# A change to a kernel

A Trainium2 kernel in Tile. Each change is traced through the code before it is run; then its result is given, and at the end why.

## The inputs

From the reference program:

~~~python
D_MODEL = 2048
BATCH = 1
SEQ = 256
DEPTH = 1
CHUNK = 64
D_MIX = D_MODEL
D_A = D_MIX // 2
D_B = D_MIX - D_A
GROUP_DIM = 64
N_GROUPS_A = D_A // GROUP_DIM
N_GROUPS_B = D_B // GROUP_DIM
CONV_A_WIDTH = 3
CONV_B_WIDTH = 31
D_IN = 3 * D_A + 2 * D_B
D_FF = 4 * D_MODEL
EPS = 1e-6
HEAD_DIM = 128
H_A = 4
H_B = 6
H_C = 6
N_HEADS = H_A + H_B + H_C
H_SOFT = H_B + H_C
MIX_WIDTH = N_HEADS * HEAD_DIM
N_BRANCH = 3
D_FF_2 = -(-(8 * D_MODEL) // (3 * 256)) * 256
Q_BLOCK = 128
MOBA_BLOCK = 256
MOBA_TOPK = 3
MOBA_Q_CHUNK = 32
DILATIONS = ((128, 1), (512, 4), (2048, 16))
BAND_BLOCK = 128
N_BUCKETS = 32
MAX_DISTANCE = 2048
RMS_EPS = 1e-6
NEG_INF = -1e30
_drawn_inputs = setup_inputs
def setup_inputs(seed=0):
    out = dict(first_inputs(seed))
    for name, value in second_inputs(seed + 1).items():
        if name != "x":
            out[name + "_2"] = value
    return out
def setup_inputs(seed=0):
    import zlib
    import numpy as np
    out = dict(_drawn_inputs(seed))
    spreads = {}
    factors = {'ln_b_gain': 5.358,
     'ln_b_bias': 6.458,
     'mix_post_gain': 3.519,
     'mlp_pre_gain': 4.043,
     'mlp_post_gain': 4.452,
     'g_mix_2': 8.0,
     'q_gain_2': 8.0,
     'k_gain_2': 8.0,
     'g_ffn_2': 6.31}
    for name, (base, spread) in spreads.items():
        noise = np.random.default_rng([zlib.crc32(name.encode()), seed]).standard_normal(out[name].shape)
        drawn = base * np.exp(spread * noise) if base else spread * noise
        out[name] = __import__('jax').numpy.asarray(drawn.astype(out[name].dtype))
    for name, factor in factors.items():
        out[name] = (out[name] * factor).astype(out[name].dtype)
    return out
~~~

## The kernel

This version passes the check below. Lines that stand in the diff are not repeated here, as marked.

~~~python
import math
import numpy as np
import concourse.bass as bass
import concourse.tile as tile
from concourse import mybir
from concourse.masks import make_identity
F32 = mybir.dt.float32
FR = mybir.dt.float32r
AF = mybir.ActivationFunctionType
ALU = mybir.AluOpType
AX = mybir.AxisListType
PSUM = bass.MemoryType.PSUM
P = 128
D = 2048
S = 256
NT = 2
C = 512
NC4 = 4
D_FF = 8192
D_FF2 = 5632
EPS = 1e-6
NEG = -1e30
SCALE = 128.0 ** -0.5
BVEC = 384
# ... lines 25 to 31 stand in the diff
    stp = tc.tile_pool(name="stp", bufs=N_STAGE)
    rp = tc.tile_pool(name="rp", bufs=N_RING)
    ap = tc.tile_pool(name="ap", bufs=N_A4)
    tp_ = tc.tile_pool(name="tp", bufs=2)
    sp = tc.tile_pool(name="sp", bufs=8)
    pa = tc.tile_pool(name="pa", bufs=4, space=PSUM)
# ... lines 38 to 44 stand in the diff
        return ap.tile(list(shape), dt, tag="a4", name=name)
    def t5(name, tag="t5", bufs=None, cols=C):
        return tmp.tile([P, cols], F32, tag=tag, name=name, **({"bufs": bufs} if bufs else {}))
    def sm(name, n=1):
        return sp.tile([P, 8], F32, tag="sm", name=name, bufs=24)[:, :n]
    def psa(name):
# ... lines 51 to 113 stand in the diff
                    base=0, channel_multiplier=1)
    past = cp.tile([P, 384], F32, name="past")
    G.memset(past, 1.0)
    G.affine_select(out=past[:, 0:256], in_=past[:, 0:256], pattern=[[1, 256]], compare_op=ALU.is_gt,
                    fill=0.0, base=0, channel_multiplier=-1)
    G.affine_select(out=past[:, 256:384], in_=past[:, 256:384], pattern=[[1, 128]], compare_op=ALU.is_gt,
                    fill=0.0, base=0, channel_multiplier=-1)
# ... lines 121 to 139 stand in the diff
        rs = sm(f"rs_{name}", n)
        G.tensor_tensor(rs, ms, nhalf[:, :n], ALU.pow)
        return rs
    def total(cols, n, name):
        s = sm(f"tot_{name}")
        V.tensor_reduce(s, cols[:, :n], AX.X, ALU.add)
        return s
    def sumsq(src, acc, name):
        junk = t5(f"junk_{name}", tag="junk", bufs=1)
        A.activation(junk, src, AF.Square, accum_out=acc)
    def transp(src, name):
        ps = pst(f"tp_{name}")
        for i in range(4):
            T.transpose(ps[:, i * P:(i + 1) * P], src[:, i * P:(i + 1) * P], ident)
        return ps.rearrange("p (c t) -> p c t", c=4)
# ... lines 155 to 178 stand in the diff
                "(k p) c -> p k c", p=P))
# ... lines 180 to 195 stand in the diff
                for i in range(2):
# ... lines 197 to 203 stand in the diff
                ws = {g: load(g) for g in gs}
                for t in range(NT):
                    for g in gs:
# ... lines 207 to 213 stand in the diff
            t = a4(f"{name}_row{i}", shape=(P, 2, C))
            nc.gpsimd.dma_start(t, a[name][0, 1024 * i:1024 * (i + 1)].rearrange(
# ... lines 216 to 270 stand in the diff
            A.copy(cvT[i][:, :, t * P:(t + 1) * P], tps)
            if t == 1:
                acc = a4(f"ca{i}")
                ca[i] = acc
                for s in range(3):
                    for ct in range(4):
                        c8 = 4 * i + ct
                        wc = cT[:, C_CA + (2 - s) * 8 + c8:C_CA + (2 - s) * 8 + c8 + 1]
                        if s == 0:
                            V.tensor_scalar(acc[:, ct, :], cvT[i][:, ct, :], wc, None, ALU.mult)
# ... lines 281 to 410 stand in the diff
    acc = [a4(f"acc{n}", shape=(P, NT, C)) for n in range(NC4)]
    for p in range(1, 8):
        up(2 * p)
# ... lines 414 to 506 stand in the diff
            pr = t5(f"pr{i}{hh}", tag="s0", cols=384)
            st = sm(f"st{i}{hh}", 6)
            parts = ((slice(0, P), slice(P, S)), (slice(P, 384), slice(0, S)))
# ... lines 510 to 516 stand in the diff
            rd = sm(f"rd{i}{hh}", 2)
# ... lines 518 to 560 stand in the diff
                m = mg[n][:, t, :]
                if b == 0:
                    V.tensor_tensor(m, ps, gt[n, b][:, t, :], ALU.mult)
                else:
# ... lines 565 to 624 stand in the diff
        pair(2 * p)
        pair(2 * p + 1)
        down2(2 * p - 2, 2 * p)
# ... lines 628 to 633 stand in the diff
    df = np.maximum(d, 1).astype(f)
    large = 16 + (np.log(df / f(16)) / f(math.log(2048 / 16)) * f(16)).astype(np.int32)
    return np.where(d < 16, d, np.minimum(large, 31))
def _constants():
    d = 255 - np.arange(BVEC)
    b = _bucket(d)
    oh = np.zeros((34, BVEC), np.float32)
    ok = d >= 0
    oh[b[ok], np.nonzero(ok)[0]] = 1.0
    cnt = (d <= 128).astype(int) + (d % 4 == 0) + (d % 16 == 0)
    cnt = np.where(ok, cnt, 0)
    oh[32] = np.where(ok, 0.0, NEG)
    oh[33] = np.where(cnt > 0, np.log(np.maximum(cnt, 1)), NEG)
    rows = np.zeros((2, 12), np.float32)
    rows[0, :6] = 1.0
    rows[1, 6:] = 1.0
    return oh, rows
_INS = ['x', 'mix_pre_gain', 'w_in', 'conv_a_w', 'conv_b_w', 'conv_b_bias', 'ln_b_gain', 'ln_b_bias',
        'w_out', 'mix_post_gain', 'mlp_pre_gain', 'w_up', 'w_down', 'mlp_post_gain', 'g_mix_2', 'w_in_2',
        'q_gain_2', 'k_gain_2', 'w_branch_2', 'w_out_2', 'g_ffn_2', 'w_gu_2', 'w_down_2', 'rel_bias_2']
def kernel(**inputs):
    import concourse.bacc as bacc
    from concourse.bass_utils import run_bass_kernel_spmd
    nc = bacc.Bacc("TRN2", target_bir_lowering=False, num_devices=1)
    feed = {n: np.ascontiguousarray(inputs[n]) for n in _INS}
    feed["onehot"], feed["head_rows"] = _constants()
    arrays, aps = {}, {}
    for n, arr in feed.items():
        arrays[f"in_{n}_dram"] = arr
        aps[n] = nc.dram_tensor(f"in_{n}_dram", arr.shape, mybir.dt.from_np(arr.dtype), kind="ExternalInput").ap()
    aps["out"] = nc.dram_tensor("out_0_dram", (1, S, D), F32, kind="ExternalOutput").ap()
    with tile.TileContext(nc) as tc:
        tile_two_blocks(tc, aps)
    r = run_bass_kernel_spmd(nc, [arrays], core_ids=[0])
    return r.results[0]["out_0_dram"]
~~~

## The check

Each version is built for the chip and then run in the instruction-level simulator with its race detector on. The run must end, and the outputs must be finite and agree with the reference within bounds. A version can fail by a data race, a semaphore race, a deadlock, NaN or inf, wrong values, a read of memory that it has not written, or a refusal by the build. The simulator fills memory that was never written with NaN and refuses most reads of bytes that still belong to an earlier tile. Tile gives a tile its slot at its first write; tiles of one tag take their slots in the order in which the code first writes them, while other ready work may be reordered; a deadlock over slots is found when the kernel is built.

## Change 1, to the kernel above

~~~diff
--- before.py
+++ after.py
@@ -25,7 +25,10 @@
 N_RING = 7
 N_STAGE = 5
 N_A4 = 24
-BG_RATE = 1.0
+LAT = 3500.0
+CONV_PACE = 640.0
+POOL = (2, 5)
+EDGE = (1, 3, 5)
 def tile_two_blocks(tc, a):
     nc = tc.nc
     cp = tc.tile_pool(name="cp", bufs=1)
@@ -38,7 +41,8 @@
     pt = tc.tile_pool(name="pt", bufs=4, space=PSUM)
     dp = tc.tile_pool(name="dp", bufs=1, space=bass.MemoryType.DRAM)
     with cp as cp, stp as stp, rp as rp, ap as ap, tp_ as tp_, sp as sp, pa as pa, pt as pt, dp as dp:
-        _body(tc, nc, a, cp, stp, rp, ap, tp_, sp, pa, pt, dp)
+        with tc.manual_schedule(engines={mybir.EngineType.PE}):
+            _body(tc, nc, a, cp, stp, rp, ap, tp_, sp, pa, pt, dp)
 def _body(tc, nc, a, cp, stp, rp, ap, tmp, sp, pa, pt, dp):
     V, A, G, T = nc.vector, nc.scalar, nc.gpsimd, nc.tensor
     def a4(name, dt=F32, shape=(P, 4, S)):
@@ -51,63 +55,80 @@
         return pa.tile([P, C], F32, tag="acc", name=name)
     def pst(name):
         return pt.tile([P, C], F32, tag="pt", name=name)
-    queue = []
-    def bg(budget):
-        while queue and budget > 0:
+    clock = [0.0]
+    tasks = []
+    class Task:
+        def __init__(self, gen, delay=0.0):
+            self.gen, self.due, self.over = gen, clock[0] + delay, False
+        def step(self):
             try:
-                budget -= next(queue[0])
+                self.due = clock[0] + (next(self.gen) or 0.0)
             except StopIteration:
-                queue.pop(0)
-    def drain(gen=None):
-        while queue and (gen is None or gen in queue):
-            try:
-                next(queue[0])
-            except StopIteration:
-                queue.pop(0)
-    h = []
-    for n in range(NC4):
-        t = a4(f"x{n}", shape=(P, NT, C))
-        for tk in range(NT):
-            nc.scalar.dma_start(t[:, tk, :], a["x"][0, tk * P:(tk + 1) * P, n * C:(n + 1) * C])
-        h.append(t)
+                self.over = True
+    def spawn(gen, delay=0.0):
+        t = Task(gen, delay)
+        tasks.append(t)
+        if delay == 0:
+            run_due()
+        return t
+    def run_due():
+        for t in list(tasks):
+            while not t.over and t.due <= clock[0]:
+                t.step()
+        tasks[:] = [t for t in tasks if not t.over]
+    def advance(ns):
+        clock[0] += ns
+        run_due()
+    def need(cond):
+        while not cond():
+            live = [t for t in tasks if not t.over]
+            assert live
+            min(live, key=lambda t: t.due).step()
+        tasks[:] = [t for t in tasks if not t.over]
+    class Act:
+        def __init__(self, name):
+            self.name, self.tiles, self.done = name, None, set()
+        def part(self, tk):
+            if self.tiles is None:
+                self.tiles = (a4(f"{self.name}_hi", FR), a4(f"{self.name}_lo", FR))
+            sl = slice(tk * P, (tk + 1) * P)
+            return [x[:, :, sl] for x in self.tiles]
+        def full(self):
+            self.part(0)
+            return self.tiles
     ident = cp.tile([P, P], F32, name="ident")
     make_identity(nc, ident)
-    rows0 = tmp.tile([64, P], F32, tag="s0", name="rows0")
-    for i, nm in enumerate(("mix_pre_gain", "mlp_pre_gain", "g_mix_2", "g_ffn_2")):
+    gT = cp.tile([P, 64], F32, name="gT")
+    G_PRE, G_MLP, G_MIX2, G_FFN2 = 0, 16, 32, 48
+    C_BB, C_LG, C_LB, C_CA, C_QG, C_KG = 0, 8, 16, 24, 48, 60
+    rows_p = tmp.tile([16, P], F32, tag="s2", name="rows_p")
+    nc.scalar.dma_start(rows_p, a["mix_pre_gain"].rearrange("o (c p) -> (o c) p", p=P))
+    h = [a4(f"x{n}", shape=(P, NT, C)) for n in range(NC4)]
+    def load_x(n):
+        nc.sync.dma_start(h[n], a["x"][0, :, n * C:(n + 1) * C].rearrange("(t p) c -> p t c", p=P))
+    load_x(0)
+    nhalf = cp.tile([P, 8], F32, name="nhalf")
+    V.memset(nhalf, -0.5)
+    ps = pst("psg")
+    T.transpose(ps[:, :16], rows_p, ident[:16, :16])
+    V.tensor_copy(gT[:, 0:16], ps[:, :16])
+    rows0 = tmp.tile([48, P], F32, tag="s0", name="rows0")
+    for i, nm in enumerate(("mlp_pre_gain", "g_mix_2", "g_ffn_2")):
         nc.gpsimd.dma_start(rows0[16 * i:16 * i + 16, :], a[nm].rearrange("o (c p) -> (o c) p", p=P))
-    gT = cp.tile([P, 64], F32, name="gT")
-    ps = pst("psg0")
-    T.transpose(ps[:, :64], rows0, ident[:64, :64])
-    V.tensor_copy(gT, ps[:, :64])
-    G_PRE, G_MLP, G_MIX2, G_FFN2 = 0, 16, 32, 48
     rows1 = tmp.tile([72, P], F32, tag="s1", name="rows1")
-    r = 0
-    for nm in ("conv_b_bias", "ln_b_gain", "ln_b_bias"):
-        nc.gpsimd.dma_start(rows1[r:r + 8, :], a[nm].rearrange("o (c p) -> (o c) p", p=P))
-        r += 8
+    for i, nm in enumerate(("conv_b_bias", "ln_b_gain", "ln_b_bias")):
+        nc.gpsimd.dma_start(rows1[8 * i:8 * i + 8, :], a[nm].rearrange("o (c p) -> (o c) p", p=P))
     nc.gpsimd.dma_start(rows1[24:48, :], a["conv_a_w"].rearrange("o k (c p) -> (o k c) p", p=P))
     nc.gpsimd.dma_start(rows1[48:60, :], a["q_gain_2"][0])
     nc.gpsimd.dma_start(rows1[60:72, :], a["k_gain_2"][0])
-    cT = cp.tile([P, 72], F32, name="cT")
-    ps = pst("psg1")
-    T.transpose(ps[:, :72], rows1, ident[:72, :72])
-    V.tensor_copy(cT, ps[:, :72])
-    C_BB, C_LG, C_LB, C_CA, C_QG, C_KG = 0, 8, 16, 24, 48, 60
     rows2 = tmp.tile([124, 2, P], F32, tag="s2", name="rows2")
     cbw = a["conv_b_w"].rearrange("o k (c p) -> (o k c) p", p=P)
     for i in range(2):
         nc.gpsimd.dma_start(rows2[:, i, :], cbw[124 * i:124 * i + 124, :])
-    wbT = cp.tile([P, 248], F32, name="wbT")
-    ps = pst("psg2")
-    for i in range(2):
-        T.transpose(ps[:, 124 * i:124 * i + 124], rows2[:, i, :], ident[:124, :124])
-    V.tensor_copy(wbT, ps[:, :248])
+    cT = cp.tile([P, 72], F32, name="cT")
+    wbT = t5("wbT", tag="tb", cols=S)
     ones = cp.tile([P, P], F32, name="ones")
     G.memset(ones, 1.0)
-    eps_c = cp.tile([P, 4], F32, name="eps_c")
-    nhalf = cp.tile([P, 8], F32, name="nhalf")
-    G.memset(nhalf, -0.5)
-    G.memset(eps_c, EPS)
     stri = cp.tile([P, P], F32, name="stri")
     G.memset(stri, 1.0)
     G.affine_select(out=stri, in_=stri, pattern=[[-1, P]], compare_op=ALU.is_gt, fill=0.0,
@@ -121,19 +142,29 @@
     relc = cp.tile([34, 12], F32, name="relc")
     nc.gpsimd.dma_start(relc[0:32, :], a["rel_bias_2"])
     nc.gpsimd.dma_start(relc[32:34, :], a["head_rows"])
-    onehot = t5("onehot")
+    onehot = t5("onehot", tag="ev", bufs=3)
     nc.gpsimd.dma_start(onehot[0:34, :BVEC], a["onehot"])
     bias_dram = dp.tile([12, BVEC], F32, name="bias_dram")
-    ps = pst("psb")
-    T.matmul(ps[:12, :BVEC], relc, onehot[:34, :BVEC], start=True, stop=True)
-    bvec = t5("bvec", tag="t5b")
-    V.tensor_copy(bvec[:12, :BVEC], ps[:12, :BVEC])
-    nc.gpsimd.dma_start(bias_dram, bvec[:12, :BVEC])
-    skew = []
-    for i in range(12):
-        sk = dp.tile([P, BVEC], F32, name=f"skew{i}")
-        nc.gpsimd.dma_start(sk, bias_dram[i].partition_broadcast(P))
-        skew.append(sk)
+    skew = [dp.tile([P, BVEC], F32, name=f"skew{i}") for i in range(12)]
+    def constants():
+        ps = pst("psg0")
+        T.transpose(ps[:, :48], rows0, ident[:48, :48])
+        V.tensor_copy(gT[:, 16:64], ps[:, :48])
+        ps = pst("psg1")
+        T.transpose(ps[:, :72], rows1, ident[:72, :72])
+        V.tensor_copy(cT, ps[:, :72])
+        ps = pst("psg2")
+        for i in range(2):
+            T.transpose(ps[:, 124 * i:124 * i + 124], rows2[:, i, :], ident[:124, :124])
+        V.tensor_copy(wbT[:, :248], ps[:, :248])
+        ps = pst("psb")
+        T.matmul(ps[:12, :BVEC], relc, onehot[:34, :BVEC], start=True, stop=True)
+        bvec = t5("bvec")
+        V.tensor_copy(bvec[:12, :BVEC], ps[:12, :BVEC])
+        nc.gpsimd.dma_start(bias_dram, bvec[:12, :BVEC])
+        for i in range(12):
+            nc.gpsimd.dma_start(skew[i], bias_dram[i].partition_broadcast(P))
+        yield 0
     def rstd(ssq, n, width, name):
         ms = sm(f"ms_{name}", n)
         V.tensor_scalar(ms, ssq, 1.0 / width, EPS, ALU.mult, ALU.add)
@@ -155,24 +186,21 @@
     def split(src, hi, lo):
         A.copy(hi, src)
         V.tensor_tensor(lo, src, hi.bitcast(F32), ALU.subtract)
-    def gained(src, goff, n, tk, hi, lo, name):
+    def gained(src, goff, n, tk, act, name):
         tps = transp(src, name)
         m = tmp.tile([P, 4, P], F32, tag="gm", name=f"gm_{name}", bufs=2)
         g = gT[:, goff + 4 * n:goff + 4 * n + 4]
         V.tensor_tensor(m, tps, g.unsqueeze(2).to_broadcast([P, 4, P]), ALU.mult)
-        sl = slice(tk * P, (tk + 1) * P)
-        split(m, hi[:, :, sl], lo[:, :, sl])
-    def lhs(hi, lo):
-        return [(hi[i // 4][:, i % 4, :], lo[i // 4][:, i % 4, :]) for i in range(4 * len(hi))]
-    def hl(name):
-        return a4(f"{name}_hi", FR), a4(f"{name}_lo", FR)
+        split(m, *act.part(tk))
+        act.done.add(tk)
+    def lhs(acts):
+        return [(x, i) for x in acts for i in range(4)]
     jobs = [0]
-    def job(w, r0, c0, act, evac, stagger=False, rate=None):
+    def job(w, r0, c0, act, evac, stagger=False, pool=()):
         j = jobs[0]
         jobs[0] += 1
         K = len(act)
         pss = [psa(f"acc_{j}_{t}") for t in range(NT)]
-        ws = []
         def load(g):
             st = stp.tile([P, 2, C], F32, tag="st", name=f"st_{j}_{g}")
             nc.sync.dma_start(st, w[r0 + 2 * P * g:r0 + 2 * P * (g + 1), c0:c0 + C].rearrange(
@@ -180,16 +208,19 @@
             wh = rp.tile([P, 2, C], FR, tag="wh", name=f"wh_{j}_{g}")
             wl = rp.tile([P, 2, C], FR, tag="wl", name=f"wl_{j}_{g}")
             A.copy(wh, st)
-            V.tensor_tensor(wl, st, wh.bitcast(F32), ALU.subtract)
-            bg(rate if rate is not None else 1400)
+            (G if g in pool else V).tensor_tensor(wl, st, wh.bitcast(F32), ALU.subtract)
             return wh, wl
         def mm(t, k, wh, wl):
-            hi, lo = act[k]
+            x, c = act[k]
+            if t not in x.done:
+                need(lambda: t in x.done)
+            hi, lo = x.tiles
             sl = slice(t * P, (t + 1) * P)
             i = k % 2
-            T.matmul(pss[t], hi[:, sl], wh[:, i, :], start=(k == 0), stop=False)
-            T.matmul(pss[t], hi[:, sl], wl[:, i, :], start=False, stop=False)
-            T.matmul(pss[t], lo[:, sl], wh[:, i, :], start=False, stop=(k == K - 1))
+            T.matmul(pss[t], hi[:, c, sl], wh[:, i, :], start=(k == 0), stop=False)
+            T.matmul(pss[t], hi[:, c, sl], wl[:, i, :], start=False, stop=False)
+            T.matmul(pss[t], lo[:, c, sl], wh[:, i, :], start=False, stop=(k == K - 1))
+            advance(640.0)
         if not stagger:
             for g in range(K // 2):
                 wh, wl = load(g)
@@ -197,7 +228,7 @@
                     for t in range(NT):
                         mm(t, 2 * g + i, wh, wl)
             for t in range(NT):
-                evac(t, pss[t])
+                spawn(evac(t, pss[t]))
         else:
             for b0 in range(0, K // 2, 4):
                 gs = range(b0, min(b0 + 4, K // 2))
@@ -207,7 +238,7 @@
                         for i in range(2):
                             mm(t, 2 * g + i, *ws[g])
                     if gs[-1] == K // 2 - 1:
-                        evac(t, pss[t])
+                        spawn(evac(t, pss[t]))
     def gain_rows(name):
         out = []
         for i in range(2):
@@ -216,55 +247,79 @@
                 "(b c) -> b c", b=2).partition_broadcast(P))
             out.append(t)
         return [out[n // 2][:, n % 2, :] for n in range(NC4)]
-    xhl = [hl(f"xT{n}") for n in range(NC4)]
-    rs1 = []
-    for tk in range(NT):
-        ssq = sm(f"ssq_x{tk}", 4)
-        for n in range(NC4):
-            gained(h[n][:, tk, :], G_PRE, n, tk, *xhl[n], f"x{tk}{n}")
-            sumsq(h[n][:, tk, :], ssq[:, n:n + 1], f"x{tk}{n}")
-        rs1.append(rstd(total(ssq, 4, f"x{tk}"), 1, D, f"x{tk}"))
-    xact = lhs([t[0] for t in xhl], [t[1] for t in xhl])
+    xacts = [Act(f"xT{n}") for n in range(NC4)]
+    rs1 = [None, None]
+    def first(n):
+        if n > 0:
+            load_x(n)
+            yield 3000
+        for tk in range(NT):
+            gained(h[n][:, tk, :], G_PRE, n, tk, xacts[n], f"x{tk}{n}")
+    def stats():
+        for tk in range(NT):
+            ssq = sm(f"ssq_x{tk}", 4)
+            for n in range(NC4):
+                sumsq(h[n][:, tk, :], ssq[:, n:n + 1], f"x{tk}{n}")
+            rs1[tk] = rstd(total(ssq, 4, f"x{tk}"), 1, D, f"x{tk}")
+            yield 1500
+    for n in range(NC4):
+        tasks.append(Task(first(n), max(0.0, 5200.0 * (n - 1) + 100)))
+    tasks.append(Task(stats(), 15000.0))
+    tasks.append(Task(constants(), 19000.0))
+    xact = lhs(xacts)
     w_in = a["w_in"][0]
     keep = {}
     uT, cb, cvT, ca = {}, {}, {}, {}
-    yhl = {}
-    def ev_scaled(key, tag):
+    ya = [Act(f"ya{i}") for i in range(2)]
+    yb = [Act(f"yb{i}") for i in range(2)]
+    conv_ready = set()
+    def ev_scaled(key):
         def f(t, ps):
-            o = t5(f"{key}_{t}", tag=tag, bufs=2)
+            o = t5(f"{key}_{t}", tag="hold", bufs=2)
             A.activation(o, ps, AF.Copy, scale=rs1[t])
             keep[key, t] = o
+            yield 0
         return f
     def ev_gate(i):
         def f(t, ps):
             sg = t5(f"sg_{i}_{t}", tag="t5")
             A.activation(sg, ps, AF.Sigmoid, scale=rs1[t])
-            g = t5(f"g_{i}_{t}", tag="t5b")
+            g = t5(f"g_{i}_{t}", tag="ev", bufs=3)
             V.tensor_tensor(g, keep["val", t], sg, ALU.mult)
+            yield LAT
             tps = transp(g, f"g{i}{t}")
             if t == 0:
                 uT[i] = a4(f"uT{i}")
             A.copy(uT[i][:, :, t * P:(t + 1) * P], tps)
+            if t == 1:
+                conv_ready.add(i)
         return f
-    def conv_b(i):
-        u = uT[i]
-        acc = a4(f"cb{i}")
-        cb[i] = acc
-        for s in range(31):
-            for ct in range(4):
-                c8 = 4 * i + ct
-                wcol = wbT[:, (30 - s) * 8 + c8:(30 - s) * 8 + c8 + 1]
-                if s == 0:
-                    V.tensor_scalar(acc[:, ct, :], u[:, ct, :], wcol, cT[:, C_BB + c8:C_BB + c8 + 1],
-                                    ALU.mult, ALU.add)
-                else:
-                    V.scalar_tensor_tensor(acc[:, ct, s:], u[:, ct, :S - s], wcol, acc[:, ct, s:],
-                                           ALU.mult, ALU.add)
-                yield 400
+    def conv_b():
+        for i in range(2):
+            while i not in conv_ready:
+                yield 1500
+            u = [pst(f"u{i}{j}").rearrange("p (c t) -> p c t", c=2) for j in range(2)]
+            for j in range(2):
+                A.copy(u[j], uT[i][:, 2 * j:2 * j + 2, :])
+            acc = a4(f"cb{i}")
+            cb[i] = acc
+            for s in range(31):
+                for ct in range(4):
+                    c8 = 4 * i + ct
+                    wcol = wbT[:, (30 - s) * 8 + c8:(30 - s) * 8 + c8 + 1]
+                    if s == 0:
+                        V.tensor_scalar(acc[:, ct, :], u[ct // 2][:, ct % 2, :], wcol,
+                                        cT[:, C_BB + c8:C_BB + c8 + 1], ALU.mult, ALU.add)
+                    else:
+                        V.scalar_tensor_tensor(acc[:, ct, s:], u[ct // 2][:, ct % 2, :S - s], wcol,
+                                               acc[:, ct, s:], ALU.mult, ALU.add)
+                    yield CONV_PACE
+        yield from norm_b()
     def ev_v(i):
         def f(t, ps):
-            cv = t5(f"cv_{i}_{t}", tag="t5")
+            cv = t5(f"cv_{i}_{t}", tag="ev", bufs=3)
             V.scalar_tensor_tensor(cv, ps, rs1[t], keep["c", t], ALU.mult, ALU.mult)
+            yield LAT
             tps = transp(cv, f"cv{i}{t}")
             if t == 0:
                 cvT[i] = a4(f"cvT{i}")
@@ -281,130 +336,135 @@
                         else:
                             V.scalar_tensor_tensor(acc[:, ct, s:], cvT[i][:, ct, :S - s], wc,
                                                    acc[:, ct, s:], ALU.mult, ALU.add)
+                    yield 2500
         return f
     def ev_b(i):
         def f(t, ps):
-            b = t5(f"b_{i}_{t}", tag="t5")
+            b = t5(f"b_{i}_{t}", tag="ev", bufs=3)
             A.activation(b, ps, AF.Copy, scale=rs1[t])
+            yield LAT
             tps = transp(b, f"b{i}{t}")
-            sl = slice(t * P, (t + 1) * P)
             y = tmp.tile([P, 4, P], F32, tag="gm", name=f"ya_{i}_{t}", bufs=2)
-            V.tensor_tensor(y, tps, ca[i][:, :, sl], ALU.mult)
-            if t == 0:
-                yhl[i] = hl(f"ya{i}")
-            split(y, yhl[i][0][:, :, sl], yhl[i][1][:, :, sl])
+            V.tensor_tensor(y, tps, ca[i][:, :, t * P:(t + 1) * P], ALU.mult)
+            split(y, *ya[i].part(t))
+            ya[i].done.add(t)
         return f
-    for i in range(2):
-        job(w_in, 0, 3072 + C * i, xact, ev_scaled("val", "hold"))
-        job(w_in, 0, 4096 + C * i, xact, ev_gate(i))
-        queue.append(conv_b(i))
-    for i in range(2):
-        job(w_in, 0, 1024 + C * i, xact, ev_scaled("c", "hold"))
-        job(w_in, 0, 2048 + C * i, xact, ev_v(i))
-    for i in range(2):
-        job(w_in, 0, C * i, xact, ev_b(i))
+    def to_columns(cols, name):
+        ps = pst(name)
+        for t in range(NT):
+            dg = t5(f"dg_{name}{t}", tag="tb", cols=P)
+            V.tensor_scalar(dg, ident, cols[:, t:t + 1], None, ALU.mult)
+            T.matmul(ps[:, t * P:(t + 1) * P], ones, dg, start=True, stop=True)
+        return ps
+    def channel_sum(src, ps, i):
+        for t in range(NT):
+            for ct in range(4):
+                T.matmul(ps[:, t * 8 + 4 * i + ct:t * 8 + 4 * i + ct + 1], src[:, ct, t * P:(t + 1) * P],
+                         ones[:, 0:1], start=True, stop=True)
     def norm_b():
-        mu = pst("mu")
-        for c8 in range(8):
-            T.matmul(mu[:, :S], ones, cb[c8 // 4][:, c8 % 4, :], start=(c8 == 0), stop=(c8 == 7))
-        mus = t5("mus", tag="t5", cols=S)
-        A.activation(mus, mu[:, :S], AF.Copy, scale=1.0 / 1024)
-        yield 0
+        yield 1000
+        mp = pst("mu")
+        for i in range(2):
+            channel_sum(cb[i], mp, i)
+        mu = sm("mu", 2)
+        V.tensor_reduce(mu, mp[:, :16].rearrange("p (t c) -> p t c", t=2), AX.X, ALU.add)
+        V.tensor_scalar(mu, mu, 1.0 / 1024, None, ALU.mult)
+        yield 1000
+        mT = to_columns(mu, "muT")
+        for i in range(2):
+            V.tensor_tensor(cb[i], cb[i], mT[:, :S].unsqueeze(1).to_broadcast([P, 4, S]), ALU.subtract)
+        sq = []
+        for i in range(2):
+            sq.append(a4(f"sqb{i}"))
+            A.activation(sq[i], cb[i], AF.Square)
+        yield 4500
         var = pst("var")
         for i in range(2):
-            V.tensor_tensor(cb[i], cb[i], mus.unsqueeze(1).to_broadcast([P, 4, S]), ALU.subtract)
-            yield 1200
-        for i in range(2):
-            sq = a4(f"sqb{i}")
-            A.activation(sq, cb[i], AF.Square)
-            for t in range(NT):
-                for ct in range(4):
-                    T.matmul(var[:, t * 8 + 4 * i + ct:t * 8 + 4 * i + ct + 1], sq[:, ct, t * P:(t + 1) * P],
-                             ones[:, 0:1], start=True, stop=True)
-            yield 500
+            channel_sum(sq[i], var, i)
         vs = sm("vs", 2)
         V.tensor_reduce(vs, var[:, :16].rearrange("p (t c) -> p t c", t=2), AX.X, ALU.add)
         rs = rstd(vs, 2, 1024, "lnb")
-        rT = pst("rT")
-        for t in range(NT):
-            dg = t5(f"dg{t}", tag="t5", cols=P)
-            V.tensor_scalar(dg, ident, rs[:, t:t + 1], None, ALU.mult)
-            T.matmul(rT[:, t * P:(t + 1) * P], ones, dg, start=True, stop=True)
-        yield 500
-        rTs = t5("rTs", tag="t5", cols=S)
-        A.copy(rTs, rT[:, :S])
+        yield 2500
+        rT = to_columns(rs, "rT")
         for i in range(2):
-            V.tensor_tensor(cb[i], cb[i], rTs.unsqueeze(1).to_broadcast([P, 4, S]), ALU.mult)
-            yield 1200
-        for i in range(2):
+            V.tensor_tensor(cb[i], cb[i], rT[:, :S].unsqueeze(1).to_broadcast([P, 4, S]), ALU.mult)
             for ct in range(4):
                 c8 = 4 * i + ct
                 A.activation(cb[i][:, ct, :], cb[i][:, ct, :], AF.Silu, bias=cT[:, C_LB + c8:C_LB + c8 + 1],
                              scale=cT[:, C_LG + c8:C_LG + c8 + 1])
-            yhl[2 + i] = hl(f"yb{i}")
-            split(cb[i], *yhl[2 + i])
-            yield 1200
-    queue.append(norm_b())
+            split(cb[i], *yb[i].full())
+            yb[i].done.update((0, 1))
+            yield 2500
+    for i in range(2):
+        job(w_in, 0, 3072 + C * i, xact, ev_scaled("val"), pool=POOL if i else ())
+        job(w_in, 0, 4096 + C * i, xact, ev_gate(i), pool=POOL if i else ())
+        if i == 0:
+            spawn(conv_b())
+    for i in range(2):
+        job(w_in, 0, 1024 + C * i, xact, ev_scaled("c"), pool=POOL)
+        job(w_in, 0, 2048 + C * i, xact, ev_v(i), pool=POOL)
+    for i in range(2):
+        job(w_in, 0, C * i, xact, ev_b(i), pool=POOL)
     w_out = a["w_out"][0]
     grow = gain_rows("mix_post_gain")
     o = [a4(f"o{n}", shape=(P, NT, C)) for n in range(NC4)]
     for n in range(NC4):
         def ev(t, ps, n=n):
             A.copy(o[n][:, t, :], ps)
-        job(w_out, 0, C * n, lhs(*zip(yhl[0], yhl[1])), ev)
-    drain()
+            yield 0
+        job(w_out, 0, C * n, lhs(ya), ev, pool=POOL)
     def post_norm(acc, grows, goff, name):
-        nhl = [hl(f"{name}T{n}") for n in range(NC4)]
+        nact = [Act(f"{name}T{n}") for n in range(NC4)]
         rs_next = [None, None]
         ssq_o = [sm(f"ssqo_{name}{t}", 4) for t in range(NT)]
-        def finish(tk):
-            ro = rstd(total(ssq_o[tk], 4, f"o_{name}{tk}"), 1, D, f"o_{name}{tk}")
-            ssq = sm(f"ssq_{name}{tk}", 4)
-            for n in range(NC4):
-                u = t5(f"u_{name}{tk}{n}", tag="t5")
-                V.scalar_tensor_tensor(u, acc[n][:, tk, :], ro, grows[n], ALU.mult, ALU.mult)
-                V.tensor_tensor(h[n][:, tk, :], h[n][:, tk, :], u, ALU.add)
-                gained(h[n][:, tk, :], goff, n, tk, *nhl[n], f"{name}{tk}{n}")
-                sumsq(h[n][:, tk, :], ssq[:, n:n + 1], f"{name}{tk}{n}")
-            rs_next[tk] = rstd(total(ssq, 4, f"{name}{tk}"), 1, D, f"{name}{tk}")
         def ev(n):
             def f(t, ps):
-                V.tensor_tensor(acc[n][:, t, :], acc[n][:, t, :], ps, ALU.add)
-                sumsq(acc[n][:, t, :], ssq_o[t][:, n:n + 1], f"o_{name}{t}{n}")
-                if n == NC4 - 1:
-                    finish(t)
+                av = acc[n][:, t, :]
+                V.tensor_tensor(av, av, ps, ALU.add)
+                sumsq(av, ssq_o[t][:, n:n + 1], f"o_{name}{t}{n}")
+                if n < NC4 - 1:
+                    V.tensor_tensor(av, av, grows[n], ALU.mult)
+                    return
+                ro = rstd(total(ssq_o[t], 4, f"o_{name}{t}"), 1, D, f"o_{name}{t}")
+                ssq = sm(f"ssq_{name}{t}", 4)
+                for m in range(NC4):
+                    hv = h[m][:, t, :]
+                    if m == NC4 - 1:
+                        V.tensor_tensor(av, av, grows[n], ALU.mult)
+                    V.scalar_tensor_tensor(hv, acc[m][:, t, :], ro, hv, ALU.mult, ALU.add)
+                    yield 3500 if m == 0 else 1900
+                    gained(hv, goff, m, t, nact[m], f"{name}{t}{m}")
+                for m in range(NC4):
+                    sumsq(h[m][:, t, :], ssq[:, m:m + 1], f"{name}{t}{m}")
+                rs_next[t] = rstd(total(ssq, 4, f"{name}{t}"), 1, D, f"{name}{t}")
             return f
-        return nhl, rs_next, ev
-    nhl, rs2, ev = post_norm(o, grow, G_MLP, "m")
-    yb = lhs(*zip(yhl[2], yhl[3]))
+        return nact, rs_next, ev
+    mact, rs2, ev = post_norm(o, grow, G_MLP, "m")
     for n in range(NC4):
-        job(w_out, 1024, C * n, yb, ev(n), stagger=(n == NC4 - 1))
-    mact = lhs(*zip(*nhl))
+        job(w_out, 1024, C * n, lhs(yb), ev(n), stagger=(n == NC4 - 1))
+    mact = lhs(mact)
     w_up, w_down = a["w_up"][0], a["w_down"][0]
-    acc = None
-    grow = None
-    zhl = {}
+    zact = [Act(f"zT{f}") for f in range(16)]
     def up(f):
         def ev(t, ps):
             rl = t5(f"rl{f}_{t}", tag="t5")
             A.activation(rl, ps, AF.Relu, scale=rs2[t])
-            z = t5(f"z{f}_{t}", tag="t5b")
+            z = t5(f"z{f}_{t}", tag="ev", bufs=3)
             A.activation(z, rl, AF.Square)
+            yield LAT
             tps = transp(z, f"z{f}{t}")
-            if t == 0:
-                zhl[f] = hl(f"zT{f}")
-            sl = slice(t * P, (t + 1) * P)
-            split(tps, zhl[f][0][:, :, sl], zhl[f][1][:, :, sl])
-        job(w_up, 0, C * f, mact, ev, stagger=(f == 0))
+            split(tps, *zact[f].part(t))
+            zact[f].done.add(t)
+        job(w_up, 0, C * f, mact, ev, stagger=(f == 0), pool=EDGE if f == 0 else ())
     def down(p, ev_last=None):
-        act = lhs(*zip(zhl[2 * p], zhl[2 * p + 1]))
         for n in range(NC4):
             def ev(t, ps, n=n):
                 if p == 0:
                     A.copy(acc[n][:, t, :], ps)
                 else:
                     V.tensor_tensor(acc[n][:, t, :], acc[n][:, t, :], ps, ALU.add)
-            job(w_down, 1024 * p, C * n, act, ev_last(n) if ev_last else ev,
+                yield 0
+            job(w_down, 1024 * p, C * n, lhs(zact[2 * p:2 * p + 2]), ev_last(n) if ev_last else ev,
                 stagger=(ev_last is not None and n == NC4 - 1))
     up(0)
     up(1)
@@ -414,93 +474,104 @@
         up(2 * p + 1)
         down(p - 1)
     grow = gain_rows("mlp_post_gain")
-    nhl, rs3, ev = post_norm(acc, grow, G_MIX2, "p")
+    hact, rs3, ev = post_norm(acc, grow, G_MIX2, "p")
     down(7, ev)
-    hact = lhs(*zip(*nhl))
+    hact = lhs(hact)
     h_dram = dp.tile([P, NC4, NT, C], F32, name="h_dram")
-    for n in range(NC4):
-        nc.gpsimd.dma_start(h_dram[:, n], h[n])
+    def spill():
+        for n in range(NC4):
+            nc.gpsimd.dma_start(h_dram[:, n], h[n])
+        yield 0
     w_in2 = a["w_in_2"][0]
-    qT, kT, vv, ohl = {}, {}, {}, {}
+    qT, kT, vv = {}, {}, {}
+    oact = [Act(f"oT{i}") for i in range(4)]
+    heads_done = [0] * 4
     def ev_qk(store, i, goff, nm):
         def f(t, ps):
-            raw = t5(f"{nm}{i}_{t}", tag="t5")
+            raw = t5(f"{nm}{i}_{t}", tag="ev" if i == 0 else "t5", bufs=3 if i == 0 else 2)
             A.activation(raw, ps, AF.Copy, scale=rs3[t])
-            if t == 0:
-                store[i] = a4(f"{nm}T{i}")
-            dst = store[i][:, :, t * P:(t + 1) * P]
             if i == 0:
-                A.copy(dst, transp(raw, f"{nm}{i}{t}"))
+                yield LAT
+                tps = transp(raw, f"{nm}{i}{t}")
+                if t == 0:
+                    store[i] = a4(f"{nm}T{i}")
+                A.copy(store[i][:, :, t * P:(t + 1) * P], tps)
                 return
-            sq = t5(f"{nm}sq{i}_{t}", tag="t5b")
+            sq = t5(f"{nm}sq{i}_{t}", tag="junk", bufs=1)
             A.activation(sq, raw, AF.Square)
             ss = sm(f"{nm}ss{i}{t}", 4)
             V.tensor_reduce(ss, sq.rearrange("p (h d) -> p h d", h=4), AX.X, ALU.add)
             rq = rstd(ss, 4, P, f"{nm}{i}{t}")
-            qn = t5(f"{nm}n{i}_{t}", tag="t5b")
+            qn = t5(f"{nm}n{i}_{t}", tag="ev", bufs=3)
             V.tensor_tensor(qn.rearrange("p (h d) -> p h d", h=4), raw.rearrange("p (h d) -> p h d", h=4),
                             rq.unsqueeze(2).to_broadcast([P, 4, P]), ALU.mult)
+            yield 2 * LAT
             tps = transp(qn, f"{nm}{i}{t}")
+            if t == 0:
+                store[i] = a4(f"{nm}T{i}")
             g = cT[:, goff + 4 * (i - 1):goff + 4 * i]
-            V.tensor_tensor(dst, tps, g.unsqueeze(2).to_broadcast([P, 4, P]), ALU.mult)
+            V.tensor_tensor(store[i][:, :, t * P:(t + 1) * P], tps, g.unsqueeze(2).to_broadcast([P, 4, P]),
+                            ALU.mult)
         return f
     def ev_v2(i):
         def f(t, ps):
             if t == 0:
                 vv[i] = a4(f"v{i}", shape=(P, NT, C))
             A.activation(vv[i][:, t, :], ps, AF.Copy, scale=rs3[t])
+            if t == 1:
+                att = stick if i == 0 else soft
+                tasks.append(Task(att(i, (0, 1)), 1000.0))
+                tasks.append(Task(att(i, (2, 3)), 3500.0))
+            yield 0
         return f
-    def finish_head(i, hh, ops_, lo_slice=None):
-        split(ops_, ohl[i][0][:, hh, :], ohl[i][1][:, hh, :])
     def pv(i, hh, pT, ops_):
         v = vv[i]
         hs = slice(hh * P, (hh + 1) * P)
         T.matmul(ops_[:, 0:S], v[:, 0, hs], pT[:, 0:S], start=True, stop=False)
         T.matmul(ops_[:, P:S], v[:, 1, hs], pT[:, S:S + P], start=False, stop=True)
-    def stick(i):
-        ohl[i] = hl(f"oT{i}")
-        for hh in range(4):
+        hi, lo = oact[i].full()
+        split(ops_[:, :S], hi[:, hh, :], lo[:, hh, :])
+        heads_done[i] += 1
+        if heads_done[i] == 4:
+            oact[i].done.update((0, 1))
+    def stick(i, heads):
+        for hh in heads:
             q, k = qT[i][:, hh, :], kT[i][:, hh, :]
             zp = pst(f"z_s{hh}")
             T.matmul(zp[:, 0:S], k[:, 0:P], q, start=True, stop=True)
             T.matmul(zp[:, S:384], k[:, P:S], q[:, P:S], start=True, stop=True)
             z = t5(f"zs{hh}", tag="s2", cols=384)
             A.activation(z, zp[:, :384], AF.Copy, scale=SCALE)
-            yield 0
             e = t5(f"e{hh}", tag="s1", cols=384)
             V.scalar_tensor_tensor(e, z, -1.0, z, ALU.mult, ALU.min)
             A.activation(e, e, AF.Exp)
             A.activation(e, e, AF.Ln, bias=1.0)
-            yield 700
             lb = t5(f"lb{hh}", tag="s0", cols=384)
             V.scalar_tensor_tensor(lb, z, 0.0, e, ALU.min, ALU.subtract)
-            yield 700
             l1 = t5(f"l1{hh}", tag="s1", cols=384)
             V.tensor_tensor(l1, lb, z, ALU.subtract)
             V.tensor_tensor(l1, l1, past, ALU.mult)
-            yield 1000
+            yield 7000
             af = pst(f"af{hh}")
             T.matmul(af[:, 0:S], stri, l1[:, 0:S], start=True, stop=False)
             T.matmul(af[:, P:S], ones, l1[:, S:384], start=False, stop=True)
             T.matmul(af[:, S:384], stri, l1[:, S:384], start=True, stop=True)
-            yield 0
             V.tensor_tensor(lb, lb, af[:, :384], ALU.add)
             w = t5(f"w{hh}", tag="s2", cols=384)
             A.activation(w, lb, AF.Exp)
             V.tensor_tensor(w, w, past, ALU.mult)
-            yield 1000
+            yield 5000
             op = pst(f"op_s{hh}")
             pv(i, hh, w, op)
-            finish_head(i, hh, op[:, :S])
-            yield 700
-    def soft(i):
-        ohl[i] = hl(f"oT{i}")
-        for hh in range(4):
+            yield 1500
+    def soft(i, heads):
+        for hh in heads:
             head = 4 * i + hh - 4
             q, k = qT[i][:, hh, :], kT[i][:, hh, :]
             tb = t5(f"tb{i}{hh}", tag="tb", cols=S)
             nc.gpsimd.dma_start(tb, bass.AP(tensor=skew[head].tensor, offset=skew[head].offset + 127,
                                             ap=[[BVEC - 1, P], [1, S]]))
+            yield 2500
             lp = pst(f"lp{i}{hh}")
             T.matmul(lp[:, 0:P], q[:, 0:P], k[:, 0:P], start=True, stop=True)
             T.matmul(lp[:, P:384], q[:, P:S], k, start=True, stop=True)
@@ -510,7 +581,6 @@
             for t, (cs, bs) in enumerate(parts):
                 V.scalar_tensor_tensor(pr[:, cs], lp[:, cs], SCALE, tb[:, bs], ALU.mult, ALU.add)
                 V.tensor_reduce(st[:, t:t + 1], pr[:, cs], AX.X, ALU.max)
-                yield 900
             V.tensor_scalar(st[:, 2:4], st[:, 0:2], -1.0, None, ALU.mult)
             for t, (cs, bs) in enumerate(parts):
                 A.activation(pr[:, cs], pr[:, cs], AF.Exp, bias=st[:, 2 + t:3 + t], accum_out=st[:, 4 + t:5 + t])
@@ -518,43 +588,43 @@
             V.reciprocal(rd, st[:, 4:6])
             for t, (cs, bs) in enumerate(parts):
                 V.tensor_scalar(pr[:, cs], pr[:, cs], rd[:, t:t + 1], None, ALU.mult)
-            yield 700
+            yield 6500
             pp = pst(f"pp{i}{hh}")
             T.transpose(pp[:, 0:P], pr[:, 0:P], ident)
             T.transpose(pp[:, P:S], pr[:, P:S], ident)
             T.transpose(pp[:, S:384], pr[:, S:384], ident)
             pT = t5(f"pT{i}{hh}", tag="s1", cols=384)
             A.copy(pT, pp[:, :384])
-            yield 0
+            yield LAT
             op = pst(f"op{i}{hh}")
             pv(i, hh, pT, op)
-            finish_head(i, hh, op[:, :S])
-            yield 700
+            yield 0
     for i in range(4):
-        job(w_in2, 0, C * i, hact, ev_qk(qT, i, C_QG, "q"), stagger=(i == 0))
+        job(w_in2, 0, C * i, hact, ev_qk(qT, i, C_QG, "q"), stagger=(i == 0), pool=EDGE if i == 0 else ())
+        if i == 0:
+            spawn(spill())
         job(w_in2, 0, 2048 + C * i, hact, ev_qk(kT, i, C_KG, "k"))
         job(w_in2, 0, 4096 + C * i, hact, ev_v2(i))
-        queue.append(stick(i) if i == 0 else soft(i))
     w_br, w_out2 = a["w_branch_2"][0], a["w_out_2"][0]
-    mhl = {}
-    gt = {}
+    mgact = [Act(f"mT{n}") for n in range(NC4)]
+    gt, mg = {}, {}
     def gates(n):
         for b in range(3):
-            gt[n, b] = a4(f"gate{n}{b}", shape=(P, NT, C))
             def ev(t, ps, b=b):
+                if t == 0:
+                    gt[n, b] = a4(f"gate{n}{b}", shape=(P, NT, C))
                 A.activation(gt[n, b][:, t, :], ps, AF.Sigmoid, scale=rs3[t])
+                yield 0
             job(w_in2, 0, 6144 + 2048 * b + C * n, hact, ev)
-    mg = {}
+    def merge_out(n, t):
+        tps = transp(mg[n][:, t, :], f"mg{n}{t}")
+        split(tps, *mgact[n].part(t))
+        mgact[n].done.add(t)
     def fin(n):
         for t in range(NT):
-            tps = transp(mg[n][:, t, :], f"mg{n}{t}")
-            if t == 0:
-                mhl[n] = hl(f"mT{n}")
-            sl = slice(t * P, (t + 1) * P)
-            split(tps, mhl[n][0][:, :, sl], mhl[n][1][:, :, sl])
-            yield 700
+            merge_out(n, t)
+            yield 2500
     def branches(n):
-        oact = lhs(*zip(*[ohl[i] for i in range(4)]))
         mg[n] = a4(f"mg{n}", shape=(P, NT, C))
         for b, (k0, k1) in enumerate(((0, 4), (4, 10), (10, 16))):
             def ev(t, ps, b=b):
@@ -565,60 +635,59 @@
                     u = t5(f"mu{n}{t}{b}", tag="t5")
                     V.tensor_tensor(u, ps, gt[n, b][:, t, :], ALU.mult)
                     V.tensor_tensor(m, m, u, ALU.add)
-            job(w_br, P * k0, C * n, oact[k0:k1], ev, stagger=(n == 3 and b == 2))
+                if n == 3 and b == 2:
+                    yield LAT
+                    merge_out(n, t)
+                yield 0
+            job(w_br, P * k0, C * n, lhs(oact)[k0:k1], ev, stagger=(n == 3 and b == 2))
     for n in range(NC4):
         gates(n)
-        if n == 0:
-            drain()
         if n == 3:
-            queue.extend(fin(i) for i in range(3))
+            for i in range(3):
+                tasks.append(Task(fin(i), 1000.0 + 5000.0 * i))
         branches(n)
-    queue.append(fin(3))
-    drain()
-    h3 = []
+    h3 = [a4(f"h3_{n}", shape=(P, NT, C)) for n in range(NC4)]
     for n in range(NC4):
-        t = a4(f"h3_{n}", shape=(P, NT, C))
-        nc.gpsimd.dma_start(t, h_dram[:, n])
-        h3.append(t)
-    mgact = lhs(*zip(*[mhl[n] for n in range(4)]))
-    fhl = [hl(f"fT{n}") for n in range(NC4)]
+        nc.gpsimd.dma_start(h3[n], h_dram[:, n])
+    facts = [Act(f"fT{n}") for n in range(NC4)]
     ssq4 = [sm(f"ssq4{t}", 4) for t in range(NT)]
     rs4 = [None, None]
     for n in range(NC4):
         def ev(t, ps, n=n):
             hv = h3[n][:, t, :]
             V.tensor_tensor(hv, hv, ps, ALU.add)
-            gained(hv, G_FFN2, n, t, *fhl[n], f"f{t}{n}")
+            yield 1500 if n == 3 else LAT
+            gained(hv, G_FFN2, n, t, facts[n], f"f{t}{n}")
             sumsq(hv, ssq4[t][:, n:n + 1], f"f{t}{n}")
             if n == 3:
                 rs4[t] = rstd(total(ssq4[t], 4, f"f{t}"), 1, D, f"f{t}")
-        job(w_out2, 0, C * n, mgact, ev, stagger=(n in (0, 3)))
-    fact = lhs(*zip(*fhl))
+        job(w_out2, 0, C * n, lhs(mgact), ev, stagger=(n in (0, 3)))
+    fact = lhs(facts)
     w_gu, w_down2 = a["w_gu_2"][0], a["w_down_2"][0]
-    ahl = {}
+    aact = [Act(f"aT{f}") for f in range(11)]
     sgs = {}
     def pair(f):
         def ev_g(t, ps):
             sgs[t] = t5(f"sg2_{f}_{t}", tag="hold", bufs=2)
             A.activation(sgs[t], ps, AF.Silu, scale=rs4[t])
+            yield 0
         def ev_u(t, ps):
-            u = t5(f"uu{f}_{t}", tag="t5")
+            u = t5(f"uu{f}_{t}", tag="ev", bufs=3)
             V.scalar_tensor_tensor(u, ps, rs4[t], sgs[t], ALU.mult, ALU.mult)
+            yield LAT
             tps = transp(u, f"uu{f}{t}")
-            if t == 0:
-                ahl[f] = hl(f"aT{f}")
-            sl = slice(t * P, (t + 1) * P)
-            split(tps, ahl[f][0][:, :, sl], ahl[f][1][:, :, sl])
+            split(tps, *aact[f].part(t))
+            aact[f].done.add(t)
         job(w_gu, 0, C * f, fact, ev_g, stagger=(f == 0))
         job(w_gu, 0, D_FF2 + C * f, fact, ev_u)
     def down2(f0, f1, last=False):
-        act = lhs(*zip(*[ahl[f] for f in range(f0, f1)]))
         for n in range(NC4):
             def ev(t, ps, n=n):
                 V.tensor_tensor(h3[n][:, t, :], h3[n][:, t, :], ps, ALU.add)
                 if last:
                     nc.sync.dma_start(a["out"][0, t * P:(t + 1) * P, n * C:(n + 1) * C], h3[n][:, t, :])
-            job(w_down2, C * f0, C * n, act, ev, stagger=(last and n == 3))
+                yield 0
+            job(w_down2, C * f0, C * n, lhs(aact[f0:f1]), ev, stagger=(last and n == 3))
     pair(0)
     pair(1)
     for p in range(1, 5):
@@ -628,6 +697,7 @@
     pair(10)
     down2(8, 10)
     down2(10, 11, last=True)
+    need(lambda: all(t.over for t in tasks))
 def _bucket(d):
     f = np.float32
     d = np.maximum(d, 0)
~~~

### Trace

1. Hunks in order.
 - Constants: `BG_RATE` goes; `LAT`, `CONV_PACE`, `POOL`, `EDGE` come.
 - `tc.manual_schedule(engines={mybir.EngineType.PE})` wraps `_body`.
 - The `queue`/`bg`/`drain` helpers become `Task`, `spawn`, `run_due`, `advance`, `need`, `Act`.
 - Setup: `rows_p` (s2), `load_x`, `wbT` moved to tag tb, `onehot` to tag ev, `eps_c` gone, four PSUM users moved into `constants()`.
 - `gained`, `lhs` and `job` take `Act`s; `wl` may be made on GpSimd.
 - `first`/`stats` tasks; `conv_b` reads `u` in two pt banks; `norm_b` is rewritten with `to_columns`.
 - The evacuations of `post_norm`, `up`, `down`, `ev_qk`, `gates`, `branches`, `pair`, `down2` become generators; a final `need` ends them.

2. Scheduler mechanics. Does every `evac` return a generator? Each printed body holds a `yield`: `ev_b` has `yield LAT`, and the `w_out` `ev` has `yield 0`. `post_norm`'s `f` returns early for n<3, but it is still a generator, and its body runs at `spawn` through `run_due`. `ev_v2` appends tasks during `run_due`; the closing filter keeps them. `yield 0` loops until the task is over.

3. Can `need` spin? `conv_b` polls with `yield 1500` while `need` holds the clock still, so a `need` waiting on a task due later than that would loop for ever. Each K=16 job advances 32*640 = 20480. `conv_b` is spawned at 40960, and `ev_gate(0)` adds 0 to `conv_ready` by about 44.8k. The jobs there use `xacts`, all done. Half 0 of the convolution lasts 124*640 = 79360, to about 125k; `conv_ready` has 1 by about 85.8k. No polling remains when `ya` is needed. Closed.

4. First job. `need` steps `first(0)` (due 0), giving both halves of xT0. `first(1)` loads at 640 and finishes by about 3840; k=4 comes at 5120. `first(3)` loads near 10880 and finishes near 14080; k=12 comes at 15360. `stats` at 15000 sets `rs1[0]`, then `rs1[1]` about 1500 later, before the evacuations at 20480. `constants()` at 19000 precedes every reader of `cT`, `wbT` and `gT[:, 16:64]`.

5. Convolution to `yb`. Half 1 ends near 205k, when job 10 ends. `norm_b` adds 1000+1000+4500+2500+2500 and finishes near 217k; `yb` is first used after four K=8 jobs, near 246k. `ca[1]` is complete near 175k and read near 208k. In `to_columns`, ones^T times the diagonal puts token j's value in column j on every partition. `channel_sum` puts tokens on partitions; every column is a single start/stop matmul, so clearing `has_written` bits loses no sum.

6. Slots. With the PE in code order, and each tag's first writes in code order, a cycle needs more tiles live in code order than the tag has slots.
 - pt (4): `u` holds two through a conv half; every other pt tile but `rT`, which comes after both `u` pairs, is written and consumed inside one step (`zp`, `af`, `op`, `lp`, `pp`, `tps`). The second `u` pair follows the first pair's last read.
 - acc (4): every `ps` is read before the first yield.
 - ev (3): two tiles held over 3500 or 7000, against 20480 per job. `onehot` is consumed at 19000, before any `g`.
 - hold (2): the consumer runs in its immediate step before the next pair.
 - s0, s1, s2 (2): two `stick` tasks each hold at most `lb` and `l1`, or `w`. When one starts a head, `e` dies at `lb` before `l1` is written, so s1 peaks at two. `z` beside the other task's `w` makes two in s2. `soft` holds one `tb`, `pr` or `pT` per task. A task pair lasts about 31k, against 61k between pairs.
 - tb: `wbT` is last read by the last conv step, before `dg_muT1` needs a slot.
 - wh/wl: a staggered block loads four, under seven.

7. a4 (24), by peak:
 - `norm_b` end: h 4, cb 2, ya 4, grow 2, o 4, sqb 2, yb 4 = 22.
 - First `post_norm`: h 4, o 4, grow 2, yb 4, mT 8 = 22.
 - MLP loop: h 4, mT 8, acc 4, z of four blocks 8 = 24. Does z4 arrive before z0 is free? `down(0)` stands before `up(4)` in code, so z0 and z1 are dead; 24 exactly, no more.
 - Second `post_norm`: h 4, acc 4, grow 2, z 4, hT 8 = 22.
 - Attention: hT 8, oT up to 8, q/k/v at most two sets = 22; `spill` frees h before qT0 is written.
 - Gates n=3: hT 8, oT 8, gates 3, mg 3 = 22, 23 with mg3; `fin` comes after the last read of hT.
 - Tail: mT 8, mg3, h3 4, fT 8 = 21; then h3 4, fT 8, aT 8 = 20.

8. SBUF bytes per partition. ap 98304; stp 20480; rp 57344. tmp: t5 4096, ev 6144, hold 4096, junk 2048, gm 4096, s0–s2 9216, tb 2048 = 31744. sp 768. cp: 512+256+32+288+512+512+1536+48 = 3696, 3712 padded. Total 212352. The Trainium skill gives about 208 KiB usable, roughly 212,800, so about 450 bytes remain. Tight, but it fits. PSUM: 4+4 banks.

9. Operands. The conv's `scalar_tensor_tensor` has `u` as its only PSUM tensor; `acc` and `wcol` are SBUF, and the skill's PSUM page allows VectorE one PSUM tensor input. `mT` and `rT` each meet an SBUF `cb`. `A.copy(u[j], ...)` writes fp32, as that page requires. GpSimd's `wl` subtraction touches SBUF only. `eps_c` has no remaining reader; `rstd` uses the immediate.

10. Values. `post_norm` takes the sum of squares before multiplying by `grows[n]`, multiplies the last block in its own step, then forms h + acc*ro: the same algebra. `rs2[t]` and `rs3[t]` are set in the same step as the last `gained`, so `need` on block 3 implies them; `rs4` likewise. `finish_head`'s work is in `pv`, and `done` is set after four heads. `merge_out` for n=3 follows the b=2 add. The final `need` leaves no task unfinished.

11. Weighing. The riskiest new accesses are `u`'s long hold on two pt banks, closed by every other pt use during that hold ending inside its own step, and the 24-deep a4 peak, closed by `down(p - 1)` preceding the next `up`. The space margin and the unseen behaviour of `manual_schedule` remain the residual risk. No fault is found; the forecast is a pass.

Verdict before the run: it passes the check (chance of passing: 80 in 100).

### Result

The version passed the check.

## Why change 1 passed

A near version deadlocked:

~~~text
DeadlockException: Deadlock detected!
Tile tb11_9604 (needed by I-9605, InstDMACopy from kernel.py::572) is waiting for a slot of tag 'tb' of pool 'tp' (bufs=2); all of that tag's slots are held by tb10_9456, tb12_9492.
Tile dg_muT0_2191 (needed by I-2192, InstTensorScalarPtr from kernel.py::356) is waiting for a slot of tag 't5' of pool 'tp' (bufs=2); all of that tag's slots are held by b_1_0_2164, b_1_1_2166.
Tile wh_11_3_2391 (needed by I-2393, InstTensorCopy from kernel.py::210) is waiting for a slot of tag 'wh' of pool 'rp' (bufs=7); all of that tag's slots are held by wh_10_0_2180, wh_10_1_2211, wh_10_2_2249, wh_10_3_2290, wh_11_0_2328, wh_11_1_2355, wh_11_2_2373.
[cut]
~~~

From that version to this one (the hunks that bear on the fault; 8 others are left out):

~~~diff
--- before.py
+++ after.py
@@ -127,5 +127,5 @@
         nc.gpsimd.dma_start(rows2[:, i, :], cbw[124 * i:124 * i + 124, :])
     cT = cp.tile([P, 72], F32, name="cT")
-    wbT = cp.tile([P, 248], F32, name="wbT")
+    wbT = t5("wbT", tag="tb", cols=S)
     ones = cp.tile([P, P], F32, name="ones")
     G.memset(ones, 1.0)
@@ -341,5 +341,5 @@
     def ev_b(i):
         def f(t, ps):
-            b = t5(f"b_{i}_{t}", tag="t5")
+            b = t5(f"b_{i}_{t}", tag="ev", bufs=3)
             A.activation(b, ps, AF.Copy, scale=rs1[t])
             yield LAT
@@ -353,5 +353,5 @@
         ps = pst(name)
         for t in range(NT):
-            dg = t5(f"dg_{name}{t}", tag="t5", cols=P)
+            dg = t5(f"dg_{name}{t}", tag="tb", cols=P)
             V.tensor_scalar(dg, ident, cols[:, t:t + 1], None, ALU.mult)
             T.matmul(ps[:, t * P:(t + 1) * P], ones, dg, start=True, stop=True)
~~~

The riskiest point is `to_columns` running while `ev_b(1)` waits.

Counting the pacing clock, conv half 1 ends at 203520. `norm_b` issues its mean sums at 204800 and `to_columns(mu, "muT")` at 206080. `ev_b(1)` writes both `b` tiles at 204800, and after `yield LAT` transposes them at 208640. So the `dg` matmuls precede the `b` transposes in code order, which `tc.manual_schedule` very likely keeps on the PE.

In the near version `b` and `dg` share two `t5` slots. The message shows it: `dg_muT0_2191` waits for slots held by `b_1_0_2164` and `b_1_1_2166`. Those are freed only by transposes queued behind the matmul that needs `dg`. The waits of `wh_11_3_2391` and `tb11_9604` are likely consequences.

Here `b` is in `tag="ev", bufs=3` and `dg` in `tag="tb"`. In `tb`, `dg_muT0` takes the slot beside `wbT`; `dg_muT1` can take `wbT`'s, because the last convolution step has already been issued. Moving `wbT` also helps three `ev` slots to fit: by the sums of step 8, keeping its 992 bytes in `cp` would give 213344, above the about 212,800 usable.

The rule comes from the code and Tile's slot rule: with the PE kept in code order, a tile held across a `yield` until a PE instruction releases it must not share a full tag with a tile an earlier PE instruction needs.

On a chip. No chip run of this version is shown, and a pass in the simulator leaves that open.

The trace in hindsight. Step 6 decided it: "ev (3)" and the `tb` line keep the held evacuation tiles and `dg` apart. It gave only hold durations, and never noted that `to_columns` at 206080 falls between the `b` writes and their transposes, the very overlap that deadlocked the near version; so the reason is incomplete.

Step 5: "Half 1 ends near 205k" is off; the loop starts at 44800 and two halves of 79360 end at 203520. The order drawn from it stands.

Step 7's "`spill` frees h before qT0 is written" is false. The first q job is staggered, so `ev_qk` for t = 0 resumes at the sixth of the eight `mm` calls of t = 1 and writes qT0 there, while `spawn(spill())` stands after the job. The slip is harmless, since h 4, hT 8 and qT0 make 13 tiles at that point.

The sums in steps 7 and 8 recount: 24 tiles at most, 212352 bytes. The result settles the space margin and the `manual_schedule` doubt as far as the build and simulator go. Step 11 says the latter rested on unseen behaviour.

To carry over. When evacuations become delayed tasks on an engine kept in code order, list for each tag the tiles held across each delay and check that no other task issued within it needs a slot of the same full tag before the releasing instruction.
